# Seven-product blocked FFN down-projection: per-half choice of Winograd steps, deferred recombination into the next up-projection, and a rescheduled transposition of the first FFN's output

A Trainium2 kernel in Tile, reviewed for correctness before it was run.

## The reference

~~~python
import jax, jax.numpy as jnp
from jax import lax
import numpy as np
D_MODEL = 2048
BATCH = 1
SEQ = 256
DEPTH = 2
N_A = DEPTH // 2
N_B = DEPTH - N_A
MIX_W = D_MODEL
MEM_HEADS = 4
MEM_HEAD_DIM = 128
MEM_W = MEM_HEADS * MEM_HEAD_DIM
CHUNK = 128
G_HEADS = 12
G_DIM = 128
G_W = G_HEADS * G_DIM
MLA_HEADS = 12
NOPE_DIM = 128
ROPE_DIM = 64
V_DIM = 128
Q_RANK = 512
KV_RANK = 512
Q_BLOCK = 128
ROPE_THETA = 10000.0
D_FF = 5632
CONV_W = 3
EPS = 1e-6
kernel_name = "yoco_gmlp_mla_memxattn_convffn"
def rmsnorm(x, g):
    x32 = x.astype(jnp.float32)
    y = x32 * lax.rsqrt(jnp.mean(x32 * x32, axis=-1, keepdims=True) + EPS)
    return (y * g.astype(jnp.float32)).astype(x.dtype)
def rope_tables(positions, dtype):
    inv = 1.0 / (ROPE_THETA ** (jnp.arange(0, ROPE_DIM, 2, dtype=jnp.float32) / ROPE_DIM))
    ang = positions.astype(jnp.float32)[..., None] * inv
    return jnp.cos(ang).astype(dtype), jnp.sin(ang).astype(dtype)
def apply_rope(x, cos, sin):
    x1, x2 = jnp.split(x, 2, axis=-1)
    return jnp.concatenate([x1 * cos - x2 * sin, x2 * cos + x1 * sin], axis=-1)
def spatial_gating(z_u, z_v, g_v, w_sp, b_sp):
    B, S, _ = z_u.shape
    u = jax.nn.gelu(z_u, approximate=False)
    v = rmsnorm(jax.nn.gelu(z_v, approximate=False), g_v)
    vb = v.reshape(B, S // CHUNK, CHUNK, G_HEADS, G_DIM)
    w = w_sp * jnp.tril(jnp.ones((CHUNK, CHUNK), w_sp.dtype))
    sv = jnp.einsum('gts,bnsgc->bntgc', w, vb) + b_sp.T[None, None, :, :, None]
    return u * sv.reshape(B, S, G_W)
def mla_attention(q_lat, g_q_lat, w_uq, w_uk, w_uv, c_kv, k_rope, cos, sin):
    B, S, _ = q_lat.shape
    q = (rmsnorm(q_lat, g_q_lat) @ w_uq).reshape(B, S, MLA_HEADS, NOPE_DIM + ROPE_DIM)
    q_nope = q[..., :NOPE_DIM]
    q_rope = apply_rope(q[..., NOPE_DIM:], cos[:, :, None, :], sin[:, :, None, :])
    n_blk = S // Q_BLOCK
    scale = (NOPE_DIM + ROPE_DIM) ** -0.5
    k_pos = jnp.arange(S)
    def to_blocks(t):
        return jnp.moveaxis(t.reshape(B, n_blk, Q_BLOCK, *t.shape[2:]), 1, 0)
    def block(args):
        qn, qr, i = args
        qa = jnp.einsum('bqhn,rhn->bqhr', qn, w_uk)
        s = (jnp.einsum('bqhr,bkr->bhqk', qa, c_kv)
             + jnp.einsum('bqhp,bkp->bhqk', qr, k_rope)).astype(jnp.float32) * scale
        q_pos = i * Q_BLOCK + jnp.arange(Q_BLOCK)
        s = jnp.where(k_pos[None, :] <= q_pos[:, None], s, -jnp.inf)
        p = jax.nn.softmax(s, axis=-1).astype(c_kv.dtype)
        o_lat = jnp.einsum('bhqk,bkr->bqhr', p, c_kv)
        return jnp.einsum('bqhr,rhv->bqhv', o_lat, w_uv)
    o = lax.map(block, (to_blocks(q_nope), to_blocks(q_rope), jnp.arange(n_blk)))
    return jnp.moveaxis(o, 0, 1).reshape(B, S, MLA_HEADS * V_DIM)
def memory_attention(q_m, mem, g_mem, w_mem_kv):
    B, S, _ = q_m.shape
    M = mem.shape[1]
    q = q_m.reshape(B, S, MEM_HEADS, MEM_HEAD_DIM)
    kv = rmsnorm(mem, g_mem) @ w_mem_kv
    k = kv[..., :MEM_W].reshape(B, M, MEM_HEADS, MEM_HEAD_DIM)
    v = kv[..., MEM_W:].reshape(B, M, MEM_HEADS, MEM_HEAD_DIM)
    s = jnp.einsum('bshd,bmhd->bhsm', q, k).astype(jnp.float32) * (MEM_HEAD_DIM ** -0.5)
    p = jax.nn.softmax(s, axis=-1).astype(v.dtype)
    return jnp.einsum('bhsm,bmhd->bshd', p, v).reshape(B, S, MEM_W)
def conv_ffn(h, w_up, cw, cb, w_down):
    S = h.shape[1]
    a = h @ w_up
    ap = jnp.pad(a, ((0, 0), (CONV_W - 1, 0), (0, 0)))
    c = sum(ap[:, k:k + S] * cw[k] for k in range(CONV_W)) + cb
    gate, val = c[..., :D_FF], c[..., D_FF:]
    return (jax.nn.silu(gate) * val) @ w_down
def setup_inputs(seed: int = 0) -> dict:
    key = jax.random.key(seed)
    ks = jax.random.split(key, 26)
    def nrm(k, shape, scale):
        return jax.random.normal(k, shape, jnp.float32) * scale
    def gain(k, shape):
        return 1.0 + 0.05 * jax.random.normal(k, shape, jnp.float32)
    D = D_MODEL
    return {
        "x": nrm(ks[0], (BATCH, SEQ, D), 1.0),
        "mem": nrm(ks[1], (BATCH, 256, D), 1.0),
        "positions": (jnp.arange(SEQ, dtype=jnp.int32)[None, :]
                      + jax.random.randint(ks[2], (BATCH, 1), 0, 1024, dtype=jnp.int32)),
        "g_mix": gain(ks[3], (DEPTH, D)),
        "g_ffn": gain(ks[4], (DEPTH, D)),
        "g_final": gain(ks[5], (D,)),
        "w_in_a": nrm(ks[6], (N_A, D, 2 * G_W + MEM_W), D ** -0.5),
        "g_v": gain(ks[7], (N_A, G_W)),
        "w_sp": nrm(ks[8], (N_A, G_HEADS, CHUNK, CHUNK), CHUNK ** -0.5),
        "b_sp": 1.0 + 0.1 * jax.random.normal(ks[9], (N_A, G_HEADS, CHUNK), jnp.float32),
        "g_kv": gain(ks[10], (D,)),
        "w_kv_a": nrm(ks[11], (D, KV_RANK + ROPE_DIM), D ** -0.5),
        "g_kv_lat": gain(ks[12], (KV_RANK,)),
        "w_in_b": nrm(ks[13], (N_B, D, Q_RANK + MEM_W), D ** -0.5),
        "g_q_lat": gain(ks[14], (N_B, Q_RANK)),
        "w_uq": nrm(ks[15], (N_B, Q_RANK, MLA_HEADS * (NOPE_DIM + ROPE_DIM)), Q_RANK ** -0.5),
        "w_uk": nrm(ks[16], (N_B, KV_RANK, MLA_HEADS, NOPE_DIM), KV_RANK ** -0.5),
        "w_uv": nrm(ks[17], (N_B, KV_RANK, MLA_HEADS, V_DIM), KV_RANK ** -0.5),
        "g_mem": gain(ks[18], (DEPTH, D)),
        "w_mem_kv": nrm(ks[19], (DEPTH, D, 2 * MEM_W), D ** -0.5),
        "w_out": nrm(ks[20], (DEPTH, MIX_W, D), MIX_W ** -0.5),
        "w_ffn_up": nrm(ks[21], (DEPTH, D, 2 * D_FF), D ** -0.5),
        "conv_w": nrm(ks[22], (DEPTH, CONV_W, 2 * D_FF), CONV_W ** -0.5),
        "conv_b": nrm(ks[23], (DEPTH, 2 * D_FF), 0.01),
        "w_ffn_down": nrm(ks[24], (DEPTH, D_FF, D), D_FF ** -0.5),
    }
def reference(x, mem, positions, g_mix, g_ffn, g_final, w_in_a, g_v, w_sp, b_sp,
              g_kv, w_kv_a, g_kv_lat, w_in_b, g_q_lat, w_uq, w_uk, w_uv,
              g_mem, w_mem_kv, w_out, w_ffn_up, conv_w, conv_b, w_ffn_down):
    cos, sin = rope_tables(positions, x.dtype)
    c_kv = None
    k_rope = None
    for l in range(DEPTH):
        if l == N_A:
            kv = rmsnorm(x, g_kv) @ w_kv_a
            c_kv = rmsnorm(kv[..., :KV_RANK], g_kv_lat)
            k_rope = apply_rope(kv[..., KV_RANK:], cos, sin)
        h = rmsnorm(x, g_mix[l])
        if l < N_A:
            z = h @ w_in_a[l]
            main = spatial_gating(z[..., :G_W], z[..., G_W:2 * G_W], g_v[l], w_sp[l], b_sp[l])
            q_m = z[..., 2 * G_W:]
        else:
            j = l - N_A
            z = h @ w_in_b[j]
            main = mla_attention(z[..., :Q_RANK], g_q_lat[j], w_uq[j], w_uk[j], w_uv[j],
                                 c_kv, k_rope, cos, sin)
            q_m = z[..., Q_RANK:]
        mo = memory_attention(q_m, mem, g_mem[l], w_mem_kv[l])
        x = x + jnp.concatenate([main, mo], axis=-1) @ w_out[l]
        x = x + conv_ffn(rmsnorm(x, g_ffn[l]), w_ffn_up[l], conv_w[l], conv_b[l], w_ffn_down[l])
    return rmsnorm(x, g_final)
_drawn_inputs = setup_inputs
def setup_inputs(seed=0):
    import zlib
    import numpy as np
    out = dict(_drawn_inputs(seed))
    spreads = {}
    factors = {'g_v': 3.061,
     'g_kv': 5.241,
     'g_kv_lat': 5.228,
     'g_q_lat': 8.0,
     'g_mem': 8.0,
     'conv_b': 6.249}
    for name, (base, spread) in spreads.items():
        noise = np.random.default_rng([zlib.crc32(name.encode()), seed]).standard_normal(out[name].shape)
        drawn = base * np.exp(spread * noise) if base else spread * noise
        out[name] = __import__('jax').numpy.asarray(drawn.astype(out[name].dtype))
    for name, factor in factors.items():
        out[name] = (out[name] * factor).astype(out[name].dtype)
    return out
~~~

## The kernel before

This version passed the check below.

Parts that the change does not touch are left out, as marked.

~~~python
import math
from contextlib import ExitStack, nullcontext
import concourse.bass as bass
import concourse.tile as tile
from concourse import mybir
from concourse.masks import make_identity
F32 = mybir.dt.float32
F32R = mybir.dt.float32r
I32 = mybir.dt.int32
BF16 = mybir.dt.bfloat16
AF = mybir.ActivationFunctionType
ALU = mybir.AluOpType
AX = mybir.AxisListType
P = 128
D = 2048
S = 256
NB = D // P
GH = 12
GW = GH * 128
MH = 4
MW = 512
FF = 5632
FB = FF // P
QR = 512
KR = 512
ROPE = 64
HALF = ROPE // 2
THETA = 10000.0
EPS = 1e-6
FF_GROUPS = (4, 4, 3)
PLACE = 19
WARM = 7
SEVEN = (3, 5)
BOTH = ((0, 1, 2, 3, 4, 6, 5, 7),) * 2
FIRST = ((0, 1, 2, 3, 4, 5),)
def exact_pieces(value, bits, count):
    pieces, rest = [], value
    for _ in range(count):
        e = math.floor(math.log2(rest)) if rest > 0 else 0
        q = 2.0 ** (e - bits + 1)
        p = math.floor(rest / q) * q
        pieces.append(p)
        rest -= p
        if rest <= 0:
            break
    return pieces
def two_pi_pieces(scale, bits, count):
# ... lines 48 to 51 left out
    out = []
    rest = digits
    for _ in range(count):
        e = 0
        while Fraction(2) ** (e + 1) <= rest:
            e += 1
        while Fraction(2) ** e > rest:
            e -= 1
        q = Fraction(2) ** (e - bits + 1)
        p = (rest // q) * q
        out.append(float(p))
        rest -= p
    return out
class Pending(list):
    def some(self):
        for f in self.pop(0) if self else ():
            f()
    def ask(self, steps, counts):
        for n in counts:
            self.append(steps[:n])
            steps = steps[n:]
        assert not steps
class Turn:
    def __init__(self, nc, p, small, n):
        self.nc, self.p, self.n = nc, p, n
        self.small = small.rearrange("p (b n c) -> p b n c", b=4, c=32)
    def squares(self, first, count):
        src = self.p[:, first * P : (first + count) * P].rearrange("p (n b c) -> p n b c", n=count, b=4)
        self.nc.vector.transpose(self.small[:, :, first : first + count, :].rearrange("p b n c -> p n b c"), src)
    def place(self, q, b):
        lanes = lambda i: slice(32 * i, 32 * i + 32)
        out = self.p[lanes(b)].rearrange("p (n q c) -> p n q c", n=self.n, q=4)[:, :, q, :]
        self.nc.sync.dma_start(out=out, in_=self.small[lanes(q), b])
    def places(self):
        return [lambda q=q, b=b: self.place(q, b) for q in range(4) for b in range(4)]
class Kernel:
    def __init__(self, ctx, tc, t, out):
# ... lines 89 to 92 left out
        pool = lambda name, bufs=1, **k: ctx.enter_context(tc.tile_pool(name=name, bufs=bufs, **k))
# ... lines 94 to 100 left out
    def psum(self, dt=F32):
        return self.ps.tile([P, 512], dt, tag="ps", name=self.uid("ps"))
    def tmp(self, pool, shape, tag, bufs=2, dt=F32):
        return pool.tile(shape, dt, tag=tag, name=self.uid(tag), bufs=bufs)
    def chunk(self, src, nk, ncol, gains=None, twice=False, place=PLACE):
        nc, n = self.nc, nk * ncol
        raw = self.wp.tile([P, 1024], F32, tag="raw", name=self.uid("raw"), bufs=4)
        hi = self.wp.tile([P, 1088], F32R, tag="whi", name=self.uid("whi"), bufs=4)
        lo = self.wp.tile([P, 1088], F32R, tag="wlo", name=self.uid("wlo"), bufs=4)
# ... lines 110 to 129 left out
    def both_halves(self, src, gain):
        nc = self.nc
        raw = self.wp.tile([P, 1024], F32, tag="raw", name=self.uid("raw"), bufs=4)
        hi = self.wp.tile([P, 1088], F32R, tag="whi", name=self.uid("whi"), bufs=4)
        lo = self.wp.tile([P, 1088], F32R, tag="wlo", name=self.uid("wlo"), bufs=4)
# ... lines 135 to 146 left out
    def mm_fm(self, jobs):
# ... lines 148 to 151 left out
        for acc, wh, wl, x, first, last in jobs:
            mm(acc, wl, x[:, :S], start=False, stop=last)
    def gemm_fm(self, src, kbs, nblk, rhs, evict, nk=2, gain=None, hooks={}):
        banks = [self.psum() for _ in range(nblk // 2)]
        accs = [bank[:, i * S : (i + 1) * S] for bank in banks for i in range(2)]
# ... lines 157 to 172 left out
        for b, bank in enumerate(banks):
            evict(2 * b, bank.rearrange("p (b s) -> p b s", b=2))
    def mm_tm(self, acc, x, tb, wh, wl, first, last):
        mm = self.nc.tensor.matmul
        xh, xl = x[:, tb * P : (tb + 1) * P], x[:, S + tb * P : S + (tb + 1) * P]
# ... lines 178 to 180 left out
    def gemm_tm(self, src, nkb, ncol, lhs, evict, nk=2, gain=None, hooks={}, late=0):
# ... lines 182 to 184 left out
        ET = mybir.EngineType
        def half(c, tb, hi, lo):
            for i in range(nk):
                k = c * nk + i
# ... lines 189 to 195 left out
        with order(ET.PE):
            for c in range(nch):
# ... lines 198 to 203 left out
                elif not late:
                    half(c, 1, hi, lo)
                else:
                    kept.append((c, hi, lo))
                for f in hooks.get(c, ()):
                    f()
            with order(ET.DVE, ET.Activation):
                if late:
                    evict(0, accs[0])
                    for h in range(2):
                        for c, hi, lo in kept:
                            columns(c, hi, lo, h)
                        evict(1 + h, accs[1 + h])
                else:
                    for tb in range(2):
                        evict(tb, accs[tb])
    def raw_load(self, src):
        raw = self.wp.tile([P, 1024], F32, tag="raw", name=self.uid("raw"), bufs=4)
        self.nc.sync.dma_start(out=raw.rearrange("p (k c) -> p k c", k=2), in_=src)
        self.pending.some()
        return raw
    def weight_parts(self, raw):
        nc, n = self.nc, raw.shape[-1]
        hi, lo = (self.wp.tile([P, 1088], F32R, tag=tag, name=self.uid(tag), bufs=4)[:, :n] for tag in ("whi", "wlo"))
        nc.scalar.activation(hi, raw, AF.Copy)
        nc.vector.tensor_tensor(lo, raw, hi.bitcast(F32), ALU.subtract)
        view = lambda x: x.rearrange("p (k c) -> p k c", c=512)
        return view(hi), view(lo)
    def block_sums(self, pool, fp, hv):
        nc = self.nc
        sums = self.tmp(fp, [P, 2, S], "c", 3).rearrange("p a (b s) -> p (a b) s", b=2)
        a11, a21, a12, a22 = hv[:, 0, :P], hv[:, 0, P:], hv[:, 1, :P], hv[:, 1, P:]
        for i, (x, y, op) in enumerate(
            ((a21, a22, ALU.add), (sums[:, 0, :], a11, ALU.subtract), (a11, a21, ALU.subtract), (a12, sums[:, 1, :], ALU.subtract))
        ):
            nc.vector.tensor_tensor(sums[:, i, :], x, y, op)
        s7 = self.tmp(pool, [P, 2, 4, P], "s7", len(SEVEN), F32R)
        nc.scalar.activation(s7[:, 0], sums, AF.Copy)
        nc.vector.tensor_tensor(s7[:, 1], sums, s7[:, 0].bitcast(F32), ALU.subtract)
        return s7
    def three(self, acc, x, w, start=False, stop=False):
        mm = self.nc.tensor.matmul
        (xh, xl), (wh, wl) = x, w
        mm(acc, xh, wh, start=start, stop=False)
        mm(acc, xh, wl, start=False, stop=False)
        mm(acc, xl, wh, start=False, stop=stop)
    def gemm_seven(self, dn, passes, h, s7, total, fresh, pool, raw7):
        nc = self.nc
        sub = lambda o, a, b: nc.vector.tensor_tensor(o, a, b, ALU.subtract)
        add = lambda o, a, b: nc.vector.tensor_tensor(o, a, b, ALU.add)
        ET = mybir.EngineType
        steps = [(half, m) for half, order in enumerate(passes) for m in order]
        src = lambda i, c: self.rows(dn, (2 * steps[i][0] + c) * 512, 512)(2 * steps[i][1], 2)
        seven = lambda i: i < len(steps) and steps[i][1] in s7
        begins, ends = ([passes[half][at] == m for half, m in steps] for at in (0, -1))
        heavy = [[i for i in range(len(steps)) if steps[i][0] == half and seven(i)] for half in range(len(passes))]
        blocks, early, ready, later = {}, {}, {}, []
        out, side = {}, {}
        def load(i):
            half, m = steps[i]
            if not seven(i):
                blocks[i] = [self.raw_load(src(i, c)) for c in range(2)]
                return
            raw = blocks[i] = raw7()
            row = lambda j: self.rows(dn, half * 1024, 1024)(2 * m + j, 1).rearrange("p k (c n) -> p (k c) n", c=2)
            nc.sync.dma_start(out=raw[:, 0:2, :], in_=row(0))
            for c in range(2):
                nc.sync.dma_start(out=raw[:, 3 - c, :], in_=row(1)[:, c, :])
        def differences(i):
            raw = blocks[i]
            early[i] = t13, t24 = [self.tmp(pool, [P, 4, S], "gate", 2).rearrange("p (a b) s -> p a (b s)", a=2) for _ in range(2)]
            sub(t13, raw[:, 1:3, :], raw[:, 0:2, :])
            yield
            sub(t24[:, 0, :], raw[:, 2, :], t13[:, 0, :])
            sub(t24[:, 1, :], raw[:, 3, :], t24[:, 0, :])
            yield
        def prepare(i, beside=iter(())):
            raws = blocks.pop(i)
            if seven(i):
                flat = lambda x: x.rearrange("p a s -> p (a s)")
                raws = [raws[:, 0, :], flat(raws[:, 2:4, :])] + [flat(t) for t in early.pop(i)]
            ready[i] = []
            for w in raws:
                ready[i].append(self.weight_parts(w))
                next(beside, None)
        def block(k, tb):
            return tuple(h[:, k, o + tb * P : o + tb * P + P] for o in (0, S))
        def products(i):
            half, m = steps[i]
            parts = ready.pop(i)
            pick = lambda w, j: (w[0][:, j, :], w[1][:, j, :])
            if begins[i]:
                for key in ((0, 0), (0, 1), (1, 0), (1, 1)):
                    out[key] = self.psum()
            if not seven(i):
                for c in range(2):
                    for tb in range(2):
                        for j in range(2):
                            first, last = begins[i] and j == 0, ends[i] and j == 1
                            self.three(out[tb, c], block(2 * m + j, tb), pick(parts[c], j), first, last)
                return
            first, last = i == heavy[half][0], i == heavy[half][-1]
            if first:
                for key in (1, 5, 6, 7):
                    side[key] = self.psum()
            s = [(s7[m][:, 0, j, :], s7[m][:, 1, j, :]) for j in range(4)]
            b11, b2, t13, t24 = parts
            self.three(side[1], block(2 * m, 0), pick(b11, 0), first, last)
            self.three(out[0, 0], block(2 * m + 1, 0), pick(b2, 1))
            self.three(out[0, 1], s[3], pick(b2, 0))
            self.three(side[5], s[0], pick(t13, 0), first, last)
            self.three(side[7], s[2], pick(t13, 1), first, last)
            self.three(side[6], s[1], pick(t24, 0), first, last)
            self.three(out[1, 0], block(2 * m + 1, 1), pick(t24, 1))
            if last:
                later.extend(combined(half, dict(side)))
        def place(half, tb, c):
            c0 = (2 * half + c) * 512
            return total[:, tb, c0 : c0 + 512]
        def combined(half, p):
            to = {(tb, c): place(half, tb, c) for tb in range(2) for c in range(2)}
            small = lambda tag: self.tmp(pool, [P, 2, S], tag, 2).rearrange("p a s -> p (a s)")
            t = {}
            def first():
                t[1] = to[0, 0] if fresh else small("a")
                nc.scalar.activation(t[1], p[1], AF.Copy)
                t[6] = small("a")
                add(t[6], t[1], p[6])
            def row():
                t[5] = to[0, 1] if fresh else small("hv")
                add(t[5], t[6], p[5])
            def column():
                t[7] = to[1, 0] if fresh else small("hv")
                add(t[7], t[6], p[7])
            def corner():
                t[0] = to[1, 1] if fresh else t[6]
                add(t[0], t[5], p[7])
            todo = [first, row, column, corner]
            if not fresh:
                todo += [lambda k=k, at=at: add(to[at], to[at], t[k]) for k, at in ((1, (0, 0)), (5, (0, 1)), (7, (1, 0)), (0, (1, 1)))]
            return todo
        def collected(half, accs):
            return [lambda at=at, acc=acc: add(place(half, *at), place(half, *at), acc) for at, acc in accs.items()]
        with self.tc.manual_schedule(engines={ET.PE, ET.Activation, ET.DVE, ET.SP}):
            load(0)
            load(1)
            prepare(0)
            for i in range(len(steps)):
                if i + 2 < len(steps):
                    load(i + 2)
                if i + 1 < len(steps):
                    prepare(i + 1, differences(i + 2) if seven(i + 2) else iter(()))
                now, later[:] = later[:4], later[4:]
                products(i)
                for f in now:
                    f()
                if ends[i]:
                    later.extend(collected(steps[i][0], dict(out)))
            for f in later:
                f()
    def scaled(self, out, acc, r):
        self.nc.vector.tensor_tensor(out, acc, r.rearrange("p (o s) -> p o s", o=1).to_broadcast([P, 2, S]), ALU.mult)
    def split(self, hl, x):
        nc = self.nc
        nc.scalar.activation(hl[:, :S], x, AF.Copy)
        nc.vector.tensor_tensor(hl[:, S:], x, hl[:, :S].bitcast(F32), ALU.subtract)
    def split_pair(self, hl, x):
        nc = self.nc
        nc.scalar.activation(hl[:, :, :S], x, AF.Copy)
        nc.vector.tensor_tensor(hl[:, :, S:], x, hl[:, :, :S].bitcast(F32), ALU.subtract)
    def split_gain(self, hl, x, g):
        nc = self.nc
        nc.scalar.activation(hl[:, :S], x, AF.Copy, scale=g)
        nc.vector.scalar_tensor_tensor(hl[:, S:], x, g, hl[:, :S].bitcast(F32), ALU.mult, ALU.subtract)
    def rstd(self, out, sums, n, pool, tag):
        nc = self.nc
        shape = list(out.shape)
        v = self.tmp(pool, shape, tag + "v", 1)
        r = self.tmp(pool, shape, tag + "r", 1)
        q = self.tmp(pool, shape, tag + "q", 1)
        nc.vector.tensor_scalar(v, sums, 1.0 / n, EPS, ALU.mult, ALU.add)
        nc.scalar.activation(r, v, AF.Sqrt)
        nc.vector.reciprocal(r, r)
# ... lines 387 to 394 left out
    def constant_product(self, left, hl):
        acc = self.psum()[:, :S]
        self.nc.tensor.matmul(acc, left, hl[:, :S], start=True, stop=False)
        self.nc.tensor.matmul(acc, left, hl[:, S:], start=False, stop=True)
        return acc
    def square_add(self, ssum, x, first, pool):
        nc = self.nc
        q = self.tmp(pool, [P, 2, S], "sq", 2)
        nc.gpsimd.tensor_tensor(q, x, x, ALU.mult)
        if first:
            nc.gpsimd.tensor_tensor(ssum, q[:, 0, :], q[:, 1, :], ALU.add)
        else:
            for i in range(2):
                nc.gpsimd.tensor_tensor(ssum, ssum, q[:, i, :], ALU.add)
    def constants(self):
        nc, cp = self.nc, self.cp
        self.ones = cp.tile([P, P], F32, name="ones")
        nc.vector.memset(self.ones, 1.0)
        self.ones_r = cp.tile([P, P], F32R, name="ones_r")
        nc.vector.tensor_copy(self.ones_r, self.ones)
        self.kept_gains = cp.tile([P, NG], F32, name="gains")
# ... lines 416 to 419 left out
        self.cT = cp.tile([P, 2, 4, FB * 2], F32, name="cT")
# ... lines 421 to 423 left out
    def masks(self):
        nc, cp = self.nc, self.mb
        self.ident = cp.tile([P, P], F32, name="ident")
        make_identity(nc, self.ident)
        self.keep = cp.tile([P, P], F32, name="keep")
# ... lines 429 to 433 left out
        self.fold = cp.tile([P, P], F32R, name="fold")
        for h in range(2):
            nc.vector.tensor_tensor(self.fold[:, h * ROPE : (h + 1) * ROPE], i2[:, 0, :], i2[:, 1, :], ALU.add)
        self.mask = cp.tile([P, 3 * P], F32, name="mask")
# ... lines 438 to 449 left out
    def rope_tables(self, la):
        nc, t, cp = self.nc, self.t, self.cp
        pi = la.tile([P, S], I32, name="pos_i")
        nc.sync.dma_start(out=pi, in_=t["positions"].rearrange("(o s) -> o s", o=1).to_broadcast([P, S]))
        rows = la.tile([P, 96], F32, name="rope_rows")
# ... lines 455 to 459 left out
        turned = la.tile([P, 96], F32, name="rope_turned")
        nc.vector.transpose(turned, rows)
        inv = la.tile([P, 1], F32, name="inv")
# ... lines 463 to 481 left out
        self.cosT = self.mb.tile([P, S], F32, name="cosT")
        self.sinT = self.mb.tile([P, S], F32, name="sinT")
        nc.vector.tensor_scalar(self.cosT, k, -2.0, 1.0, ALU.mult, ALU.add)
        nc.vector.tensor_scalar(self.sinT, sn, sign, None, ALU.mult)
    def squares(self, total, x, h, pool):
        nc = self.nc
        x = x[:, 4 * h : 4 * h + 4, :]
# ... lines 489 to 493 left out
        nc.vector.tensor_tensor(total, total, sq, ALU.add)
    def both_sums(self, total, pool):
        nc = self.nc
        ssum = self.tmp(pool, [P, S], "ssum0", 2)
# ... lines 498 to 525 left out
    def start(self):
        nc, t, tc = self.nc, self.t, self.tc
        self.x = self.ap.tile([P, NB, S], F32, name="xT")
        self.xhl = self.operand_blocks()
        mhl = self.ap.tile([P, NB, 512], F32R, tag="big", name=self.uid("memhl"))
        self.kT = [self.mk.tile([P, MH, 2 * S], F32R, name="kT0"), self.mb.tile([P, MH, S], F32, name="kT1")]
        self.mv = [pool.tile([P, 2, MW], F32, name=self.uid("mv")) for pool in (self.mk, self.mb)]
        self.rt = self.cp.tile([P, 2], F32, name="rt0")
        self.rb = self.tmp(self.cp, [P, S], "rbc", 2)
        with tc.tile_pool(name="st", bufs=1) as st:
            self.gp = st
            first = st.tile([P, NG + NB * S], F32, name="memT")
            self.gT = first[:, :NG]
            mT = first[:, NG:].rearrange("p (k s) -> p k s", k=NB)
            mrt = st.tile([P, 2], F32, name="mrt")
            mrb = st.tile([P, S], F32, name="mrb")
            mparts = st.tile([P, 4, S], F32, name="mparts")
            xparts = st.tile([P, 4, S], F32, name="xparts")
# ... lines 544 to 554 left out
            kept = {}
            def ask(name, parts):
                kept[name] = self.both_sums(parts, st)
            def columns(name, rt):
# ... lines 559 to 645 left out
    def memory_scores(self, l, h, q, pool, p):
# ... lines 647 to 660 left out
        nc.vector.tensor_reduce(mx, acc.rearrange("p (a m) -> p a m", a=2), AX.X, ALU.max)
        nc.vector.tensor_scalar(mx, mx, -scale, None, ALU.mult)
        a4 = acc.rearrange("p (a m c) -> p a m c", a=2, m=2)
        den = self.tmp(pool, [P, 2], "den", 4)
# ... lines 665 to 667 left out
        for sb in range(2):
            nc.scalar.activation(p[:, sb], p[:, sb], AF.Copy, scale=den[:, sb : sb + 1])
    def memory_out(self, l, h, pT, hl):
        nc, v = self.nc, self.mv[l]
# ... lines 672 to 678 left out
    def operand_blocks(self):
        parts = [self.ap.tile([P, NB // 2, 512], F32R, tag=f"xhl{i}", name=self.uid("xhl")) for i in range(2)]
# ... lines 681 to 684 left out
    def next_operand(self, j, gain):
        x = self.x[:, j : j + 2, :]
        if gain is None:
            self.split_pair(self.xhl(j, 2), x)
        else:
            for i in range(2):
                self.split_gain(self.xhl(j + i, 1)[:, 0, :], x[:, i, :], gain(j + i))
        self.square_add(self.ssum, x, j == 0, self.mb)
    def w_out(self, l, hl, order, hooks={}):
        self.new_hl()
        def group(g):
            def evict(b, acc):
                self.add_residual(4 * g + b, acc)
                self.next_operand(4 * g + b, lambda j: self.gain("g_ffn", l * NB + j))
            self.gemm_fm(self.rows(self.t["w_out"][l], g * 512, 512), order, 4, lambda k: hl[:, k, :], evict, hooks=hooks if g == 0 else {})
        for g in range(4):
            group(g)
    def ffn(self, l, sums, total, fresh, raw7, after=None, hooks={}, tokens=None):
        nc, t = self.nc, self.t
        rb = self.tmp(self.cp, [P, S], "rbc", 2)
        xhl, ssum = self.xhl, self.ssum
        first = {3: [lambda: self.rstd_bc(rb, ssum, D)]}
        up, down = t["w_ffn_up"][l], t["w_ffn_down"][l]
        with self.tc.tile_pool(name=self.uid("ff"), bufs=1) as fp:
            g0 = 0
            for part, ng in enumerate(FF_GROUPS):
                last = part == len(FF_GROUPS) - 1
                s7 = {}
                h = self.ap.tile([P, NB, 512], F32R, tag="big", name=self.uid("h"))
                def conv(b, acc):
                    a = self.tmp(fp, [P, 2, S], "a", 2)
                    self.scaled(a, acc, rb)
                    c = self.tmp(fp, [P, 2, S], "c", 3)
                    for i in range(2):
                        w = lambda j: self.cT[:, l, j, b + i : b + i + 1]
# ... lines 720 to 724 left out
                for g in range(g0, g0 + ng):
                    gate = self.tmp(fp, [P, 4, S], "gate", 2)
                    def eg(b, acc):
                        c = conv(4 * g + b, acc)
                        nc.scalar.activation(gate[:, b : b + 2, :], c, AF.Silu)
                    def ev(b, acc):
                        c = conv(FB + 4 * g + b, acc)
                        hv = self.tmp(fp, [P, 2, S], "hv", 2)
                        nc.vector.tensor_tensor(hv, gate[:, b : b + 2, :], c, ALU.mult)
                        j = 4 * (g - g0) + b
                        self.split_pair(h[:, j : j + 2, :], hv)
                        if j // 2 in (SEVEN if not last else () if l == 0 else SEVEN[:1]):
                            s7[j // 2] = self.block_sums(sums, fp, hv)
                    ks = list(range(NB))
                    pinned = self.tc.manual_schedule(engines={mybir.EngineType.SP}) if fresh and last else nullcontext()
                    extra = [hooks.get((g, i), {}) for i in range(2)]
                    with pinned:
                        self.gemm_fm(self.rows(up, g * 512, 512), ks, 4, lambda k: xhl(k, 1)[:, 0, :], eg, hooks=first if g == 0 else extra[0])
                        self.gemm_fm(self.rows(up, FF + g * 512, 512), ks, 4, lambda k: xhl(k, 1)[:, 0, :], ev, hooks=extra[1])
                if last and l == 0:
                    self.new_hl()
                dn = down[g0 * 512 : (g0 + ng) * 512]
                if not last:
                    self.gemm_seven(dn, BOTH, h, s7, total, fresh and part == 0, fp, raw7)
                    g0 += ng
                    continue
                if tokens is not None:
                    self.gemm_seven(dn, FIRST, h, s7, total, False, fp, raw7)
                    for j in range(2):
                        for tb in range(2):
                            tokens(j, tb, None, last)
                for j in range(0 if tokens is None else 2, 4):
                    src = self.rows(dn, j * 512, 512)
                    if tokens is not None:
                        self.gemm_tm(
                            src, 4 * ng, 512, lambda k: h[:, k, :], lambda tb, acc: tokens(j, tb, acc, last), late=3 if last and j == 3 else 0
                        )
                        continue
                    def ed(b, acc):
                        self.add_residual(4 * j + b, acc)
                        if last:
                            after(4 * j + b)
                    self.gemm_fm(src, list(range(4 * ng)), 4, lambda k: h[:, k, :], ed)
                g0 += ng
    def layer_a(self):
        nc, t, tc = self.nc, self.t, self.tc
# ... lines 771 to 773 left out
        with ExitStack() as ctx:
            la = ctx.enter_context(tc.tile_pool(name="la", bufs=1))
            vn = la.tile([P, 2, GW], F32, name="vn")
            vs = la.tile([P, 2, 3], F32, name="vs")
            zhooks = ({2: [lambda: self.rope_tables(la)]}, {}, {})
            for c in range(3):
                def evz(tb, acc):
                    cols = slice(c * 512, (c + 1) * 512)
                    nc.scalar.activation(vn[:, tb, cols], acc, AF.Gelu, scale=rt[:, tb : tb + 1])
                    nc.scalar.activation(acc, vn[:, tb, cols], AF.Square, accum_out=vs[:, tb, c : c + 1])
                self.gemm_tm(self.rows(w, GW + c * 512, 512), NB, 512, x, evz, hooks=zhooks[c])
            vt = la.tile([P, 2], F32, name="vt")
            vr = la.tile([P, 2], F32, name="vr")
            nc.vector.tensor_reduce(vt, vs, AX.X, ALU.add)
            self.rstd(vr, vt, GW, self.cp, "rt")
            for tb in range(2):
                nc.vector.tensor_scalar(vn[:, tb, :], vn[:, tb, :], vr[:, tb : tb + 1], None, ALU.mult)
            qm = la.tile([P, MH, 2 * S], F32R, name="qm")
            wT, bb = (self.tmp(la, [P, MH * 512], tag, 1)[:, :GW].rearrange("p (g t) -> p g t", g=GH) for tag in ("turned", "square"))
            def spatial_weights():
                nc.sync.dma_start(out=bb, in_=t["b_sp"][0].rearrange("(o g) t -> o g t", o=1).to_broadcast([P, GH, P]))
                nc.sync.dma_start(out=wT, in_=t["w_sp"])
                for g in range(0, GH, 4):
                    mask = self.keep.rearrange("p (o t) -> p o t", o=1).to_broadcast([P, 4, P])
                    nc.vector.tensor_tensor(wT[:, g : g + 4, :], wT[:, g : g + 4, :], mask, ALU.mult)
            def gates(g0):
                for g in range(g0, g0 + 3):
                    acc = self.psum()
                    cols = slice(g * P, (g + 1) * P)
# ... lines 803 to 814 left out
            hl = self.ap.tile([P, NB, 512], F32R, tag="big", name=self.uid("mainhl"))
# ... lines 816 to 839 left out
    def layer_b(self):
# ... lines 841 to 849 left out
        with tc.tile_pool(name="lb", bufs=1) as lb:
            ctx = ExitStack()
            qhl = lb.tile([P, 4, 512], F32R, name="qhl")
            chl = lb.tile([P, 4, 512], F32R, name="chl")
            krs = lb.tile([P, 2, S], F32R, name="krs")
            qm = lb.tile([P, MH, S], F32, name="qm1")
            lt = ctx.enter_context(tc.tile_pool(name="lt", bufs=1))
            def latent(name):
                lat = lt.tile([P, 4, S], F32, name=name)
                sums = lt.tile([P, S], F32, name=name + "s")
# ... lines 860 to 881 left out
            kr = lt.tile([P, S], F32, name="kr")
            krhl = lt.tile([P, 2 * S], F32R, name="krhl")
# ... lines 884 to 899 left out
            hl = self.ap.tile([P, NB, 512], F32R, tag="big", name=self.uid("mainhl"))
            scratch = self.ap.tile([P, NB * 256], F32, tag="xhl0", name="scratch")
            v = scratch[:, :GW]
            values_hl = self.ap.tile([P, NB * 256], F32R, tag="xhl1", name="values_hl")
# ... lines 904 to 916 left out
            lp = ctx.enter_context(tc.tile_pool(name="lp", bufs=1))
            wuq = t["w_uq"][0]
            wuk = t["w_uk"][0].rearrange("r h n -> r (h n)")
            HD = 128 + ROPE
# ... lines 921 to 946 left out
            def scores(h):
# ... lines 948 to 972 left out
                pa[h] = p
            def turn(h):
                p = pa.pop(h)
                acc = self.psum()
# ... lines 977 to 982 left out
            def attend(h):
# ... lines 984 to 988 left out
                mm(o[:, :S], vl[:, cols], pT[:, :S], start=False, stop=False)
                mm(o[:, P:S], v[:, cols], late, start=False, stop=True)
                self.split(hl[:, h, :], o[:, :S])
            pm = scratch[:, GW : GW + MH * 512]
            memory = Turn(nc, pm, lp.tile([P, MH * 512], F32, name="small"), 4 * MH)
# ... lines 994 to 997 left out
            each = lambda f, *hs: [lambda h=h: f(h) for h in hs]
            run = lambda fs: [f() for f in fs]
            with tc.manual_schedule(engines={mybir.EngineType.SP}):
                for i in range(GH // 2):
                    queries(i)
                    keys(i)
                    if i >= 2:
                        run(each(turn, 2 * i - 4, 2 * i - 3))
                    if i in (2, 4):
                        values(i // 2)
                    if i >= 1:
                        run(each(scores, 2 * i - 2, 2 * i - 1))
                    if i >= 2:
                        run(each(attend, 2 * i - 4, 2 * i - 3))
                    if i < MH:
                        mscores(i)
                    if i in (2, 4):
                        memory.squares(4 * i - 8, 8)
                run(each(scores, 10, 11) + each(turn, 8, 9))
                self.pending.ask(memory.places(), [2, 2, 3, 3, 3, 3])
                hooks = {0: each(attend, 8, 9) + each(turn, 10, 11), 2: each(attend, 10, 11), 4: each(mout, *range(MH))}
                self.w_out(1, hl, list(range(NB)), hooks)
            ctx.close()
    def first_ffn(self):
        nc, tc = self.nc, self.tc
        with tc.tile_pool(name="sums", bufs=1) as sp:
            total = sp.tile([P, 2, D], F32, name="total")
            small = {}
            turned = total.rearrange("p a d -> p (a d)").rearrange("p (j s) -> p j s", j=NB)
            def turn(a, i):
                if a == 0:
                    small[a, i] = self.tmp(sp, [P, 1024], "s7", len(SEVEN))
                elif i == 0:
                    both = self.tmp(sp, [P, 2, 1024], "raw7", 1)
                    small[1, 0], small[1, 1] = both[:, 0, :], both[:, 1, :]
                src = total[:, a, 1024 * i : 1024 * (i + 1)]
                tc.keep_in_program_order(nc.vector.transpose(small[a, i], src))
            def place(a, i, q, b):
                lanes = lambda k: slice(32 * k, 32 * k + 32)
                c0 = a * P + 32 * b
                src = small[a, i][lanes(b)].rearrange("p (j q c) -> p j q c", q=4, c=32)[:, :, q, :]
                nc.sync.dma_start(out=turned[lanes(q), 8 * i : 8 * i + 8, c0 : c0 + 32], in_=src)
            def ask():
                order = [(a, i, q, b) for i in range(2) for a in range(2) for q in range(4) for b in range(4)]
                self.pending.ask([call(place, *at) for at in order], [2] * 32)
            def add(j):
                x = self.x[:, j : j + 4, :]
                tc.keep_in_program_order(nc.vector.tensor_tensor(x, x, turned[:, j : j + 4, :], ALU.add))
            call = lambda f, *a: lambda: f(*a)
            hooks = {
                (8, 0): {**{2 * i: [call(turn, i // 2, i % 2)] for i in range(4)}, 7: [ask]},
                (10, 0): {2 * i: [call(add, 4 * i)] for i in (0, 1)},
                (10, 1): {2 * i: [call(add, 4 * i)] for i in (2, 3)},
            }
            self.ffn(0, sp, total, True, lambda: self.tmp(sp, [P, 4, 512], "raw7", 1), after=lambda j: self.next_operand(j, None), hooks=hooks)
    def run(self):
        nc, tc, t = self.nc, self.tc, self.t
        self.constants()
        with tc.tile_pool(name="mb", bufs=1) as self.mb:
            with tc.tile_pool(name="mk", bufs=1) as self.mk:
                ET = mybir.EngineType
# ... lines 1059 to 1063 left out
        with tc.tile_pool(name="fin", bufs=1) as fin, tc.tile_pool(name="sums", bufs=1) as sums_pool:
            xt = fin.tile([P, 2, D], F32, name="xt")
            sums = fin.tile([P, 2, 5], F32, name="fsums")
            r = fin.tile([P, 2], F32, name="froot")
            half = fin.tile([P, 1], F32, name="fexp")
            nc.gpsimd.memset(half, -0.5)
            slot = lambda: self.tmp(fin, [P, NB * S], "slot", 1)
            small = slot().rearrange("p (b a j c) -> p b a j c", b=4, a=2, j=NB)
            gb = []
            def gains():
                gb.append(slot())
                nc.sync.dma_start(out=gb[0][:, :D], in_=t["g_final"].rearrange("(o d) -> o d", o=1).to_broadcast([P, D]))
            def turn(j, a):
                src = self.x[:, j : j + 8, a * P : (a + 1) * P].rearrange("p j (b c) -> p j b c", b=4)
                dst = small[:, :, a, j : j + 8, :].rearrange("p b j c -> p j b c")
                tc.keep_in_program_order(nc.vector.transpose(dst, src))
            def place(q, b):
                lanes = lambda i: slice(32 * i, 32 * i + 32)
                out = xt[lanes(b)].rearrange("p a d -> p (a d)").rearrange("p (j q c) -> p j q c", j=2 * NB, q=4)[:, :, q, :]
                tc.keep_in_program_order(nc.sync.dma_start(out=out, in_=small[lanes(q), b].rearrange("p a j c -> p (a j) c")))
            one = lambda x, tb: x[:, tb : tb + 1]
            def add(tb, c, acc, n, last, scaled=True):
                o = xt[:, tb, c]
                if acc is not None:
                    nc.vector.tensor_tensor(o, acc, o, ALU.add)
                if not last:
                    return
                junk = self.tmp(fin, [P, 512], "fjunk", 2)[:, : c.stop - c.start]
                nc.vector.tensor_tensor_reduce(
                    junk, o, o, 1.0 / D, EPS if n == 0 else sums[:, tb, n - 1 : n], ALU.mult, ALU.add, sums[:, tb, n : n + 1]
                )
                if scaled:
# ... lines 1096 to 1107 left out
            def store(engine, tb, c):
                engine.dma_start(out=self.out[0, tb * P : (tb + 1) * P, c], in_=xt[:, tb, c])
            def tokens(j, part, acc, last):
                c0 = j * 512
                if not (last and j == 3):
# ... lines 1113 to 1141 left out
INV_FREQ = [float(1.0 / (THETA ** (2.0 * i / ROPE))) for i in range(HALF)]
GAINS = (("g_mem", 32), ("g_mix", 32), ("g_ffn", 32), ("g_kv", 16), ("g_v", 12), ("g_kv_lat", 4), ("g_q_lat", 4))
NG = -(-sum(n for _, n in GAINS) // 16) * 16
_INS = ["g_final", "w_in_a", "b_sp", "w_kv_a", "w_in_b", "w_uq", "w_uk", "w_uv", "w_mem_kv", "w_out", "w_ffn_up", "w_ffn_down"]
# ... lines 1146 to 1166 left out
def kernel(**inputs):
# ... lines 1168 to 1171 left out
    for name, a in laid_out(inputs).items():
        arrays[f"in_{name}"] = a
        t[name] = nc.dram_tensor(f"in_{name}", a.shape, mybir.dt.from_np(a.dtype), kind="ExternalInput").ap()
    out = nc.dram_tensor("out_y", (1, S, D), F32, kind="ExternalOutput").ap()
# ... lines 1176 to 1180 left out
~~~

## The change

The change uses the seven-product block scheme on five of the sixteen down-projection steps instead of four, by giving each half its own order and its own set of seven-product steps. One half may now end on such a step. The PSUM evacuation and recombination are spread beside weight preparation, and what remains at the end is returned as small closures that run as hooks of the next up-projection. In the first FFN the turning of `total` back to feature-major is split by column half, so that each half is turned once its sums are complete.

~~~diff
--- before.py
+++ after.py
@@ -29,11 +29,11 @@
 EPS = 1e-6
 FF_GROUPS = (4, 4, 3)
 PLACE = 19
 WARM = 7
-SEVEN = (3, 5)
-BOTH = ((0, 1, 2, 3, 4, 6, 5, 7),) * 2
-FIRST = ((0, 1, 2, 3, 4, 5),)
+SEVEN = (3, 5, 1)
+BOTH = ((0, 1, 2, 3, 4, 6, 5, 7), (3, 5)), ((0, 1, 2, 4, 3, 6, 7, 5), (1, 3, 5))
+FIRST = (((0, 1, 2, 3, 4, 5), (3,)),)
 def exact_pieces(value, bits, count):
     pieces, rest = [], value
     for _ in range(count):
         e = math.floor(math.log2(rest)) if rest > 0 else 0
@@ -251,14 +251,14 @@
         nc = self.nc
         sub = lambda o, a, b: nc.vector.tensor_tensor(o, a, b, ALU.subtract)
         add = lambda o, a, b: nc.vector.tensor_tensor(o, a, b, ALU.add)
         ET = mybir.EngineType
-        steps = [(half, m) for half, order in enumerate(passes) for m in order]
+        steps = [(half, m) for half, (order, _) in enumerate(passes) for m in order]
         src = lambda i, c: self.rows(dn, (2 * steps[i][0] + c) * 512, 512)(2 * steps[i][1], 2)
-        seven = lambda i: i < len(steps) and steps[i][1] in s7
-        begins, ends = ([passes[half][at] == m for half, m in steps] for at in (0, -1))
+        seven = lambda i: i < len(steps) and steps[i][1] in passes[steps[i][0]][1]
+        begins, ends = ([passes[half][0][at] == m for half, m in steps] for at in (0, -1))
         heavy = [[i for i in range(len(steps)) if steps[i][0] == half and seven(i)] for half in range(len(passes))]
-        blocks, early, ready, later = {}, {}, {}, []
+        blocks, early, ready = {}, {}, {}
         out, side = {}, {}
         def load(i):
             half, m = steps[i]
             if not seven(i):
@@ -271,22 +271,22 @@
                 nc.sync.dma_start(out=raw[:, 3 - c, :], in_=row(1)[:, c, :])
         def differences(i):
             raw = blocks[i]
             early[i] = t13, t24 = [self.tmp(pool, [P, 4, S], "gate", 2).rearrange("p (a b) s -> p a (b s)", a=2) for _ in range(2)]
-            sub(t13, raw[:, 1:3, :], raw[:, 0:2, :])
-            yield
-            sub(t24[:, 0, :], raw[:, 2, :], t13[:, 0, :])
-            sub(t24[:, 1, :], raw[:, 3, :], t24[:, 0, :])
-            yield
-        def prepare(i, beside=iter(())):
+            def second():
+                sub(t24[:, 0, :], raw[:, 2, :], t13[:, 0, :])
+                sub(t24[:, 1, :], raw[:, 3, :], t24[:, 0, :])
+            return [lambda: sub(t13, raw[:, 1:3, :], raw[:, 0:2, :]), second]
+        def prepare(i, beside):
             raws = blocks.pop(i)
             if seven(i):
                 flat = lambda x: x.rearrange("p a s -> p (a s)")
                 raws = [raws[:, 0, :], flat(raws[:, 2:4, :])] + [flat(t) for t in early.pop(i)]
             ready[i] = []
             for w in raws:
                 ready[i].append(self.weight_parts(w))
-                next(beside, None)
+                if beside:
+                    beside.pop(0)()
         def block(k, tb):
             return tuple(h[:, k, o + tb * P : o + tb * P + P] for o in (0, S))
         def products(i):
             half, m = steps[i]
@@ -297,10 +297,11 @@
                     out[key] = self.psum()
             if not seven(i):
                 for c in range(2):
                     for tb in range(2):
+                        corner = tb == c == 1 and seven(i + 1) and ends[i + 1]
                         for j in range(2):
-                            first, last = begins[i] and j == 0, ends[i] and j == 1
+                            first, last = begins[i] and j == 0, (ends[i] or corner) and j == 1
                             self.three(out[tb, c], block(2 * m + j, tb), pick(parts[c], j), first, last)
                 return
             first, last = i == heavy[half][0], i == heavy[half][-1]
             if first:
@@ -308,60 +309,79 @@
                     side[key] = self.psum()
             s = [(s7[m][:, 0, j, :], s7[m][:, 1, j, :]) for j in range(4)]
             b11, b2, t13, t24 = parts
             self.three(side[1], block(2 * m, 0), pick(b11, 0), first, last)
-            self.three(out[0, 0], block(2 * m + 1, 0), pick(b2, 1))
-            self.three(out[0, 1], s[3], pick(b2, 0))
+            self.three(out[0, 0], block(2 * m + 1, 0), pick(b2, 1), False, ends[i])
+            self.three(out[0, 1], s[3], pick(b2, 0), False, ends[i])
             self.three(side[5], s[0], pick(t13, 0), first, last)
             self.three(side[7], s[2], pick(t13, 1), first, last)
+            self.three(out[1, 0], block(2 * m + 1, 1), pick(t24, 1), False, ends[i])
             self.three(side[6], s[1], pick(t24, 0), first, last)
-            self.three(out[1, 0], block(2 * m + 1, 1), pick(t24, 1))
-            if last:
-                later.extend(combined(half, dict(side)))
         def place(half, tb, c):
             c0 = (2 * half + c) * 512
             return total[:, tb, c0 : c0 + 512]
         def combined(half, p):
             to = {(tb, c): place(half, tb, c) for tb in range(2) for c in range(2)}
+            direct = fresh and not ends[heavy[half][-1]]
             small = lambda tag: self.tmp(pool, [P, 2, S], tag, 2).rearrange("p a s -> p (a s)")
             t = {}
             def first():
-                t[1] = to[0, 0] if fresh else small("a")
+                t[1] = to[0, 0] if direct else small("a")
                 nc.scalar.activation(t[1], p[1], AF.Copy)
                 t[6] = small("a")
                 add(t[6], t[1], p[6])
             def row():
-                t[5] = to[0, 1] if fresh else small("hv")
+                t[5] = to[0, 1] if direct else small("hv")
                 add(t[5], t[6], p[5])
             def column():
-                t[7] = to[1, 0] if fresh else small("hv")
+                t[7] = to[1, 0] if direct else small("hv")
                 add(t[7], t[6], p[7])
             def corner():
-                t[0] = to[1, 1] if fresh else t[6]
+                t[0] = to[1, 1] if direct else t[6]
                 add(t[0], t[5], p[7])
-            todo = [first, row, column, corner]
-            if not fresh:
-                todo += [lambda k=k, at=at: add(to[at], to[at], t[k]) for k, at in ((1, (0, 0)), (5, (0, 1)), (7, (1, 0)), (0, (1, 1)))]
-            return todo
+            adds = [lambda k=k, at=at: add(to[at], to[at], t[k]) for k, at in ((1, (0, 0)), (5, (0, 1)), (7, (1, 0)), (0, (1, 1)))]
+            return [first, row, column, corner], [] if direct else adds
         def collected(half, accs):
-            return [lambda at=at, acc=acc: add(place(half, *at), place(half, *at), acc) for at, acc in accs.items()]
+            order = ((0, 0), (0, 1), (1, 0), (1, 1))
+            def one(at):
+                o = place(half, *at)
+                if fresh and ends[heavy[half][-1]]:
+                    nc.scalar.activation(o, accs[at], AF.Copy)
+                else:
+                    add(o, o, accs[at])
+            return [lambda at=at: one(at) for at in order]
+        run = lambda fs: [f() for f in fs]
+        now, outs, sums, rest = [], [], [], []
         with self.tc.manual_schedule(engines={ET.PE, ET.Activation, ET.DVE, ET.SP}):
             load(0)
             load(1)
-            prepare(0)
+            prepare(0, [])
             for i in range(len(steps)):
+                half = steps[i][0]
                 if i + 2 < len(steps):
                     load(i + 2)
                 if i + 1 < len(steps):
-                    prepare(i + 1, differences(i + 2) if seven(i + 2) else iter(()))
-                now, later[:] = later[:4], later[4:]
+                    beside = differences(i + 2) if seven(i + 2) else []
+                    if outs:
+                        beside, outs = outs, []
+                    elif now:
+                        beside, now = [lambda fs=now: run(fs)] + beside, []
+                    prepare(i + 1, beside)
+                    run(beside)
+                    if half and i >= heavy[half][1]:
+                        run(sums[:2])
+                        sums = sums[2:]
                 products(i)
-                for f in now:
-                    f()
+                if i == heavy[half][-1]:
+                    now, adds = combined(half, dict(side))
+                    run(sums)
+                    sums = adds
                 if ends[i]:
-                    later.extend(collected(steps[i][0], dict(out)))
-            for f in later:
-                f()
+                    outs = collected(half, dict(out))
+            if seven(i):
+                run([outs.pop(3), outs.pop(0)])
+            rest = outs + now + sums
+        return rest
     def scaled(self, out, acc, r):
         self.nc.vector.tensor_tensor(out, acc, r.rearrange("p (o s) -> p o s", o=1).to_broadcast([P, 2, S]), ALU.mult)
     def split(self, hl, x):
         nc = self.nc
@@ -705,9 +725,9 @@
         xhl, ssum = self.xhl, self.ssum
         first = {3: [lambda: self.rstd_bc(rb, ssum, D)]}
         up, down = t["w_ffn_up"][l], t["w_ffn_down"][l]
         with self.tc.tile_pool(name=self.uid("ff"), bufs=1) as fp:
-            g0 = 0
+            g0, rest = 0, []
             for part, ng in enumerate(FF_GROUPS):
                 last = part == len(FF_GROUPS) - 1
                 s7 = {}
                 h = self.ap.tile([P, NB, 512], F32R, tag="big", name=self.uid("h"))
@@ -732,25 +752,29 @@
                         hv = self.tmp(fp, [P, 2, S], "hv", 2)
                         nc.vector.tensor_tensor(hv, gate[:, b : b + 2, :], c, ALU.mult)
                         j = 4 * (g - g0) + b
                         self.split_pair(h[:, j : j + 2, :], hv)
-                        if j // 2 in (SEVEN if not last else () if l == 0 else SEVEN[:1]):
+                        if j // 2 in (SEVEN if not last else () if l == 0 else FIRST[0][1]):
                             s7[j // 2] = self.block_sums(sums, fp, hv)
                     ks = list(range(NB))
                     pinned = self.tc.manual_schedule(engines={mybir.EngineType.SP}) if fresh and last else nullcontext()
-                    extra = [hooks.get((g, i), {}) for i in range(2)]
+                    extra = [dict(hooks.get((g, i), {})) for i in range(2)]
+                    for c in range(len(rest) // 2):
+                        extra[0][c] = rest[2 * c : 2 * c + 2] + extra[0].get(c, [])
+                    rest = []
                     with pinned:
                         self.gemm_fm(self.rows(up, g * 512, 512), ks, 4, lambda k: xhl(k, 1)[:, 0, :], eg, hooks=first if g == 0 else extra[0])
                         self.gemm_fm(self.rows(up, FF + g * 512, 512), ks, 4, lambda k: xhl(k, 1)[:, 0, :], ev, hooks=extra[1])
                 if last and l == 0:
                     self.new_hl()
                 dn = down[g0 * 512 : (g0 + ng) * 512]
                 if not last:
-                    self.gemm_seven(dn, BOTH, h, s7, total, fresh and part == 0, fp, raw7)
+                    rest = self.gemm_seven(dn, BOTH, h, s7, total, fresh and part == 0, fp, raw7)
                     g0 += ng
                     continue
                 if tokens is not None:
-                    self.gemm_seven(dn, FIRST, h, s7, total, False, fp, raw7)
+                    for f in self.gemm_seven(dn, FIRST, h, s7, total, False, fp, raw7):
+                        f()
                     for j in range(2):
                         for tb in range(2):
                             tokens(j, tb, None, last)
                 for j in range(0 if tokens is None else 2, 4):
@@ -1036,17 +1060,18 @@
                 lanes = lambda k: slice(32 * k, 32 * k + 32)
                 c0 = a * P + 32 * b
                 src = small[a, i][lanes(b)].rearrange("p (j q c) -> p j q c", q=4, c=32)[:, :, q, :]
                 nc.sync.dma_start(out=turned[lanes(q), 8 * i : 8 * i + 8, c0 : c0 + 32], in_=src)
-            def ask():
-                order = [(a, i, q, b) for i in range(2) for a in range(2) for q in range(4) for b in range(4)]
-                self.pending.ask([call(place, *at) for at in order], [2] * 32)
+            def ask(i):
+                order = [(a, i, q, b) for a in range(2) for q in range(4) for b in range(4)]
+                self.pending.ask([call(place, *at) for at in order], [2] * 16)
             def add(j):
                 x = self.x[:, j : j + 4, :]
                 tc.keep_in_program_order(nc.vector.tensor_tensor(x, x, turned[:, j : j + 4, :], ALU.add))
             call = lambda f, *a: lambda: f(*a)
             hooks = {
-                (8, 0): {**{2 * i: [call(turn, i // 2, i % 2)] for i in range(4)}, 7: [ask]},
+                (8, 0): {0: [call(turn, 0, 0)], 4: [call(turn, 1, 0)], 7: [call(ask, 0)]},
+                (8, 1): {0: [call(turn, 0, 1)], 2: [call(turn, 1, 1)], 4: [call(ask, 1)]},
                 (10, 0): {2 * i: [call(add, 4 * i)] for i in (0, 1)},
                 (10, 1): {2 * i: [call(add, 4 * i)] for i in (2, 3)},
             }
             self.ffn(0, sp, total, True, lambda: self.tmp(sp, [P, 4, 512], "raw7", 1), after=lambda j: self.next_operand(j, None), hooks=hooks)
~~~

## The check

The check is the build for the chip, then a run in the instruction-level simulator with its race detector on. The run must end, and the outputs must be finite and agree with the reference within bounds. The ways it can end:

A. it passes
B. a data race: two accesses to the same memory (SBUF, PSUM or DRAM) that nothing orders, a PSUM bank conflict among them
C. a semaphore race: a wait that different increments can meet, or an increment or clear that is not ordered with a wait and can change what the wait sees
D. deadlock or hang: instructions wait on each other for ever, whether the build finds the cycle, the simulator stops, or the run times out
E. NaN or inf turns up in an output or on the way
F. wrong values: finite, but they differ from the reference by more than the check allows
G. a read of memory that was never written or still holds another tile's data, or an access out of bounds
H. the build refuses the kernel: no space, an operand or instruction that the hardware rules do not allow, or a check of the builder such as low-precision accumulation
I. the chip stops the program with an error

## The review, before the run

**Step tables.** `BOTH` gives 16 steps. Half 0 has seven-product steps at i=3 and 6 and ends at 7. Half 1 has them at i=9, 12 and 15, and 15 also ends the half. `s7` gets keys 1, 3, 5, and the tag has `len(SEVEN)` = 3 slots of 4 KiB. `FIRST` has `heavy[0] == [3]`; the test `if half and i >= heavy[half][1]` short-circuits on half 0, so there is no index error.

**Lost work.** `beside, outs = outs, []` would drop `differences(i + 2)` if both existed. `outs` is live only at i=8, and step 10 is not seven-product, so nothing is dropped. At i=7 there are three entries for two pops, and `run(beside)` finishes the third before `prepare(9)`.

**PSUM.** `out` and `side` hold 4 banks each.
- Step 8 takes the side banks that `combined` released at i=7.
- Step 9 takes the out banks that `collected` released during `prepare(9)`.
- After step 15, `run([outs.pop(3), outs.pop(0)])` frees two banks, which is what the next `gemm_fm` needs (`nblk // 2`). The hooks free the rest.
- Each group fills its own bank. `start` is on the first write, and `corner` puts `stop` on `out[1, 1]` at step 14. Safe.

**Weight slots.** `whi`/`wlo` have 4 slots. `prepare(i+1)` after a seven-product step waits for `products(i)` on PE, which needs only earlier DVE and ACT work. No cycle found. `raw7` (one slot) is reloaded at i=4, 7, 10 and 13, each after the previous `prepare`. Safe.

**Recombination.** In the fresh half 1, `collected` copies first and the four adds follow; in fresh half 0 `combined` writes directly and `collected` adds. The ten `rest` closures occupy chunks 0 to 4 of the next gate GEMM. The `a` and `hv` tiles are released there, before the evictions want them. Half 0's adds run at i=12 and 13. Safe.

**Turning `total` in the first FFN: least trust.** `turned` is a view of `total`: `total.rearrange("p a d -> p (a d)").rearrange("p (j s) -> p j s", j=NB)`. Each j is 256 flat columns, so j=0..7 is flat 0..2047, which is all of `total[:, 0, :]`. `place(a, 0, ...)` writes `turned[lanes(q), 8 * i : 8 * i + 8, c0 : c0 + 32]`, that is, into `total[:, 0, 0:2048]`.

`turn(0, 1)` reads `total[:, 0, 1024:2048]`, so it must precede every place with i=0. The old hooks ran all four turns before `ask`. The new ones queue i=0 at `(8, 0)` hook 7 and run `turn(0, 1)` at `(8, 1)` hook 0.

Between them, chunk 0 of the second GEMM is loaded, and each weight load pops the queue with `pending.some()`. The body of `gemm_fm` is not shown, but layer B fixes the order. Its six-entry queue `[2, 2, 3, 3, 3, 3]` must be drained before `mout` at hook 4 for the passing version to be right, so hook c follows the load of chunk c, and probably of c+1. At least one pop therefore precedes `turn(0, 1)`.

That pop issues `place(0,0,0,0)` and `place(0,0,0,1)`. They write partitions 0..31, columns 256j + 0..63 for j=0..7. For j=4..7 this destroys `total[0:32, 0, 1024 + 256k + 0..63]`, k=0..3: 256 columns for 32 tokens, or 512 columns with two pops. `turn(0, 1)` then transposes already turned data as if it were the sums.

Tile tracks the overlap and makes the turn wait for the DMA, so the accesses are ordered: no race, no NaN, only finite wrong values. They enter `self.x` through `add(8)` and `add(12)` and pass through layer 1. The error is of the order of the FFN output itself, far above rounding. The i=1 places are safe, since both of their sources are read before `ask(1)`.

**Space.** The third `s7` slot adds 4 KiB per partition. The pools are crowded and partly unseen, so a build refusal remains possible.

**Numerics.** One more seven-product step in split fp32 adds little rounding error.

Chances: A 7%, B 3%, C 1%, D 5%, E 1%, F 73%, G 2%, H 7%, I 1%.

Forecast: F

## The result

The version gave wrong values.

~~~text
output 0 (1, 256, 2048): relative error 2.017e-01 (under 2e-2 is asked for); farthest at (0, 19, 1131): 1.514171838760376 for -0.8769349455833435
~~~

## The repair

A later version passed the same check. Against the failing version:

~~~diff
--- before.py
+++ after.py
@@ -1055,30 +1055,30 @@
                     both = self.tmp(sp, [P, 2, 1024], "raw7", 1)
                     small[1, 0], small[1, 1] = both[:, 0, :], both[:, 1, :]
                 src = total[:, a, 1024 * i : 1024 * (i + 1)]
                 tc.keep_in_program_order(nc.vector.transpose(small[a, i], src))
             def place(a, i, q, b):
                 lanes = lambda k: slice(32 * k, 32 * k + 32)
                 c0 = a * P + 32 * b
                 src = small[a, i][lanes(b)].rearrange("p (j q c) -> p j q c", q=4, c=32)[:, :, q, :]
                 nc.sync.dma_start(out=turned[lanes(q), 8 * i : 8 * i + 8, c0 : c0 + 32], in_=src)
-            def ask(i):
-                order = [(a, i, q, b) for a in range(2) for q in range(4) for b in range(4)]
-                self.pending.ask([call(place, *at) for at in order], [2] * 16)
+            def ask():
+                order = [(a, i, q, b) for i in range(2) for a in range(2) for q in range(4) for b in range(4)]
+                self.pending.ask([call(place, *at) for at in order], [2] * 32)
             def add(j):
                 x = self.x[:, j : j + 4, :]
                 tc.keep_in_program_order(nc.vector.tensor_tensor(x, x, turned[:, j : j + 4, :], ALU.add))
             call = lambda f, *a: lambda: f(*a)
             hooks = {
-                (8, 0): {0: [call(turn, 0, 0)], 4: [call(turn, 1, 0)], 7: [call(ask, 0)]},
-                (8, 1): {0: [call(turn, 0, 1)], 2: [call(turn, 1, 1)], 4: [call(ask, 1)]},
+                (8, 0): {0: [call(turn, 0, 0)], 4: [call(turn, 1, 0)]},
+                (8, 1): {0: [call(turn, 0, 1)], 1: [call(turn, 1, 1)], 2: [ask]},
                 (10, 0): {2 * i: [call(add, 4 * i)] for i in (0, 1)},
-                (10, 1): {2 * i: [call(add, 4 * i)] for i in (2, 3)},
+                (10, 1): {6 + i: [call(add, 8 + 4 * i)] for i in (0, 1)},
             }
             self.ffn(0, sp, total, True, lambda: self.tmp(sp, [P, 4, 512], "raw7", 1), after=lambda j: self.next_operand(j, None), hooks=hooks)
     def run(self):
         nc, tc, t = self.nc, self.tc, self.t
         self.constants()
         with tc.tile_pool(name="mb", bufs=1) as self.mb:
             with tc.tile_pool(name="mk", bufs=1) as self.mk:
                 ET = mybir.EngineType
                 with tc.manual_schedule(engines={ET.PE, ET.Activation, ET.DVE, ET.SP}):
~~~

## Why

**Fault.** The first FFN turns `total` in place. The destination is a view of the source: `turned = total.rearrange("p a d -> p (a d)").rearrange("p (j s) -> p j s", j=NB)`. Each j covers 256 flat columns, so the i=0 places, which write `turned[lanes(q), 8 * i : 8 * i + 8, c0 : c0 + 32]`, cover flat columns 0 to 2047. That is all of `total[:, 0, :]`, both column halves of token block 0. The change split the turning by column half i, as if the i=0 places touched only what the i=0 turns had read. They also overwrite `total[:, 0, 1024:2048]`, which `turn(0, 1)` reads.

**Order.** The version before ran all four turns at hooks 0, 2, 4 and 6 of `(8, 0)` and queued the places at hook 7. The failing version queues the i=0 places at hook 7 of `(8, 0)` with `7: [call(ask, 0)]`, and runs `0: [call(turn, 0, 1)]` only in `(8, 1)`. Weight loads of the second GEMM come in between. `raw_load` shows how a load drains the queue, with `self.pending.some()`.

One popped entry issues `place(0, 0, 0, 0)` and `place(0, 0, 0, 1)`. They write partitions 0 to 31, columns 256j to 256j+63. For j=4 to 7 this replaces 256 columns in the range that `turn(0, 1)` reads. A second pop adds b=2 and b=3 and makes it 512. The turn then transposes feature-major data as if it were sums, for tokens 0 to 31. `add(8)` and `add(12)` put the result into `self.x`.

Tile orders the turn behind the DMAs, because it tracks accesses to `total`. The result is therefore finite and wrong, with no race reported.

**Message.** The worst element is token 19, inside 0 to 31. Feature 1131 is 1024+107, which b=3 overwrites and the first pop does not. That agrees with two pops before the turn. It is weak evidence, since layer 1 mixes features afterwards.

**Repair.** The cure is the order `0: [call(turn, 0, 1)], 1: [call(turn, 1, 1)], 2: [ask]` in `(8, 1)`, with nothing queued in `(8, 0)`. All four sources are now read before any place is issued. This removes the overwrite of sums not yet read and does not merely silence the check. Merging `ask(0)` and `ask(1)` into one `ask` over 32 entries is not itself needed. Turn `(1, 1)` reads `total[:, 1, 1024:2048]`. Of the places, only the i=1 ones write there, and the failing version queued them with `ask(1)` at hook 4 of `(8, 1)`, after that turn at hook 2, so it was not at risk.

Moving the last adds from hooks 4 and 6 of `(10, 1)` to hooks 6 and 7, with `{6 + i: [call(add, 8 + 4 * i)] for i in (0, 1)}`, goes with the later `ask`. In the failing version the queue began at the same hook as in the version before and was given the same 32 entries in the same order, the last 16 of them at hook 4 of `(8, 1)`. Those adds were therefore timed as in the version that passed. Starting at hook 2 of `(8, 1)` puts the last entries four chunks later, if each chunk pops one. By that count the last entry is popped by about hook 2 of `(10, 1)`, still ahead of `add(8)` at its old hook 4. The printed code therefore does not show that the move was needed; it leaves more chunks between the last places and the adds. The later `ask` with the adds at their old hooks was not run.

The repair leaves `gemm_seven`, the step tables and `rest` as they were, so the later pass clears them of this failure.

**Not settled.** The body of `gemm_fm` is left out, so the exact number of pops before `turn(0, 1)` is inferred. The three parts of the repair were run only together.

## On a chip

The chip would give the same wrong values: the wrong order is in the program itself, and the synchronisation that Tile generates would enforce it. This rests on the kernel's code; no chip run is shown.

## The review in hindsight

The review named the cause and the letter. The deciding step was to turn the view into flat columns, "j=0..7 is flat 0..2047, which is all of `total[:, 0, :]`", and so to see that the i=0 places overwrite a source that `turn(0, 1)` had not yet read. It then compared hook positions: the queue filled at hook 7 of `(8, 0)`, the turn at hook 0 of `(8, 1)`, weight loads between.

It also settled the kind of failure correctly. Tile orders the overlapping accesses, so the outcome is wrong numbers and no race.

With `gemm_fm` left out, it took the position of the pops from layer B's six-entry queue, which must drain before `mout` at hook 4. That inference agrees with the worst token, 19, lying among the predicted 0 to 31. No real flaw is found in the argument that led to the forecast.

## What to carry to other kernels

When a transposition writes back into a view of its own source, work out in flat columns which source ranges each destination slice covers. A split that is clean on the source side can cross both halves on the destination side. If writes are queued and drained by later loads, check for each queued write that every read of the contents it replaces stands before the drain that can issue it, and that every consumer of what it writes stands after that drain. A dependency tracker orders such accesses as written, so a wrong program order can appear as wrong values with no race reported.
